# A change to a kernel

A Trainium2 kernel in raw Bass. Each change is traced through the code before it is run; then its result is given, and at the end why.

## The inputs

From the reference program:

~~~python
D_MODEL = 1024
BATCH = 1
SEQ = 256
DEPTH = 2
CTX_LEN = 256
GRID_W = 64
HEAD_DIM = 64
A_Q_HEADS = 6
A_KV_HEADS = 2
F_GROUPS = 4
F_GROUP_CH = 64
C_Q_HEADS = 6
C_KV_HEADS = 2
WINDOW = 128
Q_BLOCK = 128
ROPE_THETA = 10000.0
AXIS_ROT = HEAD_DIM // 2
D_FF = -(-8 * D_MODEL // (3 * 256)) * 256
NORM_EPS = 1e-6
NEG_INF = -1e30
Q_A_W = A_Q_HEADS * HEAD_DIM
KV_A_W = A_KV_HEADS * HEAD_DIM
F_W = F_GROUPS * F_GROUP_CH
Q_C_W = C_Q_HEADS * HEAD_DIM
KV_C_W = C_KV_HEADS * HEAD_DIM
IN_WIDTH = Q_A_W + 2 * KV_A_W + F_W + Q_C_W + 2 * KV_C_W
MIX_WIDTH = Q_A_W + F_W + Q_C_W
RMS_EPS = 1e-6
N_BRANCH = 3
A_HEADS = 6
A_WIDTH = A_HEADS * HEAD_DIM
A_BLOCK = 256
A_TOPK = 3
A_QCHUNK = 32
B_HEADS = 6
B_WIDTH = B_HEADS * HEAD_DIM
B_KV_DIM = HEAD_DIM
B_TOPK = 256
B_IDX_HEADS = 4
B_IDX_DIM = HEAD_DIM
B_QCHUNK = 128
C_GROUPS = ((128, 1), (512, 4), (2048, 16))
C_SLOTS = 4
C_HEADS = C_SLOTS * len(C_GROUPS)
C_WIDTH = C_SLOTS * HEAD_DIM
C_BLOCK = 128
def setup_inputs(seed=0):
    out = dict(first_inputs(seed))
    for name, value in second_inputs(seed + 1).items():
        if name != "x":
            out[name + "_2"] = value
    return out
def setup_inputs(seed=0):
    import zlib
    import numpy as np
    out = dict(_drawn_inputs(seed))
    spreads = {}
    factors = {'b_ada': 2.869,
     'g_mix': 3.531,
     'q_norm': 8.0,
     'k_norm': 8.0,
     'sink': 8.0,
     'norm_g_2': 3.952,
     'final_norm_g_2': 2.824}
    for name, (base, spread) in spreads.items():
        noise = np.random.default_rng([zlib.crc32(name.encode()), seed]).standard_normal(out[name].shape)
        drawn = base * np.exp(spread * noise) if base else spread * noise
        out[name] = jnp.asarray(drawn.astype(out[name].dtype))
    for name, factor in factors.items():
        out[name] = (out[name] * factor).astype(out[name].dtype)
    return out
~~~

## The kernel

This version passes the check below. Parts that the changes do not touch are left out, as marked.

~~~python
from contextlib import ExitStack
import numpy as np
import concourse.bass as bass
from concourse import mybir
ALU = mybir.AluOpType
ACT = mybir.ActivationFunctionType
AX = mybir.AxisListType
F32 = mybir.dt.float32
F32R = mybir.dt.float32r
P = 128
D = 1024
KC = D // P
HD = 64
SEQ = 256
NT = SEQ // P
DEPTH = 2
# ... lines 17 to 25 left out
UNIT = 2048
# ... lines 27 to 32 left out
    def next(self, sem, k=1):
# ... lines 34 to 37 left out
FIRST_BLOCKS = [
    dict(pieces=[(0, 512)], kind="qk", norm=True, chunk=0),
    dict(pieces=[(896, 1408)], kind="qk", norm=False, chunk=4),
    dict(pieces=[(512, 896), (1408, 1536)], kind="v", off=0),
]
FV_A, FV_F, FV_C = 0, 128, 384
SECOND_BLOCKS = [
    dict(pieces=[(1792, 1984), (2432, 2752)], kind="qk", norm=False, chunk=8, dup=True),
    dict(pieces=[(768, 1152), (1984, 2048), (2752, 2756)], kind="v", off=0),
    dict(pieces=[(0, 512)], kind="qk", norm=False, chunk=0),
    dict(pieces=[(512, 768), (1536, 1792)], kind="qk", norm=False, chunk=4),
    dict(pieces=[(2756, 3268)], kind="qk", norm=False, chunk=13),
    dict(pieces=[(3268, 3780)], kind="qk", norm=False, chunk=17),
    dict(pieces=[(3780, 4292)], kind="qk", norm=False, chunk=21),
    dict(pieces=[(4292, 4676)], kind="v", off=452),
    dict(pieces=[(4676, 5060)], kind="v", off=836),
# ... lines 54 to 58 left out
TURN_LAG = (3, 2)
HALF_GATES = [(1, 1) if i in (8, 9, 10, 11, 12) else (0, 1) if i == 18 else (1, 0) for i in range(19)]
GATES_BY = [sum(map(sum, HALF_GATES[0:i + 1])) // 2 for i in range(19)]
# ... lines 62 to 69 stand in the diff
    out = []
    for b, blk in enumerate(blocks):
        w = width(blk["pieces"])
        for t in list(tiles) + list(kv_tiles):
            lo = 384 if t in kv_tiles and blk["kind"] == "qk" else 0
            out.append((b, t, lo, w))
# ... lines 76 to 87 left out
def build_program(nc, a, consts, out):
    ctx = ExitStack()
    with ctx:
        sbuf_top = [SBUF_BASE]
        def sb(name, shape, dt=F32):
            size = 4 * int(np.prod(shape[1:]))
            t = nc.alloc_sbuf_tensor_at(name, shape, dt, offset=sbuf_top[0])
            where[name] = sbuf_top[0]
            sbuf_top[0] += -(-size // 32) * 32
            return t
        def within(name, of, at, shape, dt=F32):
            return nc.alloc_sbuf_tensor_at(name, shape, dt, offset=where[of] + at)
        def sem(name):
            return ctx.enter_context(nc.semaphore(name))
        where = {}
        resid = sb("resid", [P, 2 * NT, D])
        scr = sb("scr", [P, 2 * NT, D])
        hTh = sb("hTh", [P, KC, 4 * P], F32R)
        hTl = sb("hTl", [P, KC, 4 * P], F32R)
# ... lines 107 to 115 stand in the diff
        rope1 = sb("rope1", [P, NT, 128])
        dftC = sb("dftC", [P, 2, P])
        rope2 = sb("rope2", [P, NT, 128])
# ... lines 119 to 124 stand in the diff
        bcols = sb("bcols", [P, 96])
        mod = sb("mod", [P, DEPTH, 6, KC, 2])
        scl = sb("scl", [P, DEPTH, 2, KC, 2])
        modp = sb("modp", [P, 4, 2])
# ... lines 129 to 159 left out
        mmh = within("mmh", "qkT", 0, [P, KC, SEQ], F32R)
        mml = within("mml", "qkT", 8192, [P, KC, SEQ], F32R)
        xn2 = qkT[:, 17 * SEQ:25 * SEQ].rearrange("p (t n) -> p t n", t=2)
        isc = work[:, 0:512].rearrange("p (t n) -> p t n", t=2)
# ... lines 164 to 169 stand in the diff
        mgate = [resid[:, t, x:x + 512] for t in (2, 3) for x in (0, 512)]
        mgate += [gates[:, 1, 0, x:x + 512] for x in (0, 512)]
        mgate += [scr[:, 0, 512:1024], scr[:, 1, 0:512], scr[:, 1, 512:1024]]
        mgate += [dftL[:, t, :] for t in range(NT)] + [constg[:, :]]
        gsil = scr[:, 2:4, :].rearrange("p t (c n) -> p (t c) n", n=SEQ)
        masks2 = gates[:, 0, :, :].rearrange("p b (m t n) -> p (b m) t n", m=2, t=NT)
        grow = gates[:, 1, :, :]
        psum = ctx.enter_context(nc.psum_tensor("psum", [P, 8, 512], F32))
        ps = [psum[:, i, :] for i in range(8)]
        PJ, SC, TP = (0, 1, 2), (3, 4), (5, 6)
        TURN, OUT, BESIDE = (4, 5), 6, 7
        DOWN_LAST = (4, 5, 6, 7, 0, 1, 2, 3)
# ... lines 182 to 194 left out
        def row_order(step, l):
            found = []
# ... lines 197 to 232 left out
        def n_four(l):
            return 4 if l == 0 else 2
# ... lines 235 to 249 left out
        ada_half = sem("ada_half")
        bias_zeroed = sem("bias_zeroed")
        bias_loaded = sem("bias_loaded")
# ... lines 253 to 258 stand in the diff
        mod_ready = sem("mod_ready")
        rstd_ready = sem("rstd_ready")
        xn_ready = sem("xn_ready")
# ... lines 262 to 299 left out
        mix_split = sem("mix_split")
        picks_done = sem("picks_done")
        masks_rounded = sem("masks_rounded")
        mixT_ready = sem("mixT_ready")
# ... lines 304 to 309 left out
        ysum_done = sem("ysum_done")
# ... lines 311 to 325 left out
        X, C = (0, 1), (2, 3)
# ... lines 327 to 344 left out
        def pairs_first(l):
            found = []
# ... lines 347 to 363 left out
        def pairs_second():
            found, last = [], []
# ... lines 366 to 422 left out
        def pairs_until(step, l):
            return att[step, l][-1]["pair"] + 1
# ... lines 425 to 434 left out
        def kview(w, k0, k1, c0, c1):
            return w.rearrange("(k p) n -> p k n", p=P)[:, k0:k1, c0:c1]
# ... lines 437 to 460 left out
        for step, l in program:
            if step in ("ada", "att1"):
# ... lines 463 to 471 left out
                barriers.append(len(splits))
            if step in ("proj1", "proj2"):
                blocks, jobs = (FIRST_BLOCKS, jobs1(l)) if step == "proj1" else (SECOND_BLOCKS, jobs2)
# ... lines 475 to 505 left out
            if step == "ffn":
                nt = len(tiles_of(l))
# ... lines 508 to 512 left out
                for kind, i in order:
                    if kind == "d":
                        plan([(raw3(len(units), 1024), kview(a["w_down"][l], 2 * i, 2 * i + 2, 0, D))],
                             down_done, plan_count.next(down_done, 2 * nt))
                    else:
                        w = a["w_gate"] if kind == "g" else a["w_up"]
# ... lines 519 to 524 stand in the diff
        @block.sync
        def _(sp):
            def load(dst, src, arrived=consts_loaded):
                sp.dma_start(dst, src).then_inc(arrived, 16)
            load(crows[0:8, :], a["c"].rearrange("a (k p) -> (a k) p", p=P), early_loaded)
            load(crows[8:16, :], a["c_ctx"].rearrange("(k p) -> k p", p=P), early_loaded)
            load(ident[:, :], consts["ident"], early_loaded)
# ... lines 532 to 539 stand in the diff
                    sp.wait_ge(*units[u - RING][1])
                if u in behind_ada:
                    sp.wait_ge(ada_half, behind_ada[u])
                for dst, src in loads:
                    sp.dma_start(dst, src).then_inc(unit_loaded[u % RING], 16)
# ... lines 545 to 558 left out
            load(rope1[:, :, :], consts["rope1"])
            load(rope2[:, :, :], consts["rope2"])
            load(wmask[:, :, :], consts["wmask"])
            load(dftL[:, :, :], consts["dftL"])
            load(dftC[:, :, :], consts["dftC"])
            load(qkg[:, 0, :, :], a["q_norm"].partition_broadcast(P))
# ... lines 565 to 570 stand in the diff
                    if l == 1 and u == ffn_first[0][0] + 33 + 6:
                        load_gate_bias(1)
                        sp.dma_start(gates[:, 1, 0, :], a["g_final"].partition_broadcast(P)).then_inc(gains_loaded, 16)
                        sp.dma_start(gates[:, 1, 1, :], a["final_norm_g_2"].partition_broadcast(P))\
                            .then_inc(gains_loaded, 16)
# ... lines 576 to 582 stand in the diff
                        if kind == 2:
                            dst, src = raw3(v, 1024), w_down[:, bass.ds(2 * (i - 1) + 4 * j, 2), :]
# ... lines 585 to 590 stand in the diff
                    sp.wait_ge(gates_free, 1)
                    sp.dma_start(gates[:, 0, :, :], consts["masks2"]).then_inc(masks_loaded, 16)
                load_unit(u)
                u += 1
            for t, hf in ((0, 0), (0, 1), (1, 0), (1, 1)):
                half = slice(512 * hf, 512 * hf + 512)
                dst = out[0].rearrange("(t p) d -> p t d", p=P)[:, t, half]
                if (t, hf) == (1, 0):
                    sp.wait_ge(last_scaled, 1)
                    sp.dma_start(dst, xn2[:, t, half]).then_inc(out_stored, 16)
                    continue
                sp.wait_ge(final_ready, t + hf + 1)
                sp.dma_start(dst, scr[:, t, half]).then_inc(out_stored, 16)
            sp.wait_ge(out_stored, 64)
        @block.tensor
        def _(pe):
            c = Count()
            unit = [0]
# ... lines 609 to 624 left out
            pe.transpose(ps[2][:, 0:16], crows[:, :], ident[0:16, 0:16]).then_inc(setup_pe, 1)
            def ada_sums(la, b, at=None):
# ... lines 627 to 629 left out
                for k in range(KC):
                    if k % 4 == 0:
                        arrive(unit[0] + k // 4)
                    mm = pe.matmul(o[32 * (k % 4):32 * (k % 4) + 32, :], csil[:, k, :],
                                   raw3(unit[0] + k // 4, 512)[:, k % 4, :],
                                   start=(k < 4), stop=(k >= 4), skip_group_check=True)
                    if k % 4 == 3:
                        mm.then_inc(ada_half, 1)
# ... lines 638 to 641 left out
            def ada_spread(la, b, n, row_value, at=2):
# ... lines 643 to 647 left out
                else:
                    for x in range(4):
                        mm = pe.transpose(o[:, P * x:P * x + P], ada_rows(la, b, n)[:, P * x:P * x + P], ident[:, :])
                    mm.then_inc(ada_spread_done, 1)
# ... lines 652 to 658 left out
            def turn_sums(l):
# ... lines 660 to 662 left out
                for n in range(2):
# ... lines 664 to 667 left out
                    for kk, b in enumerate(norm_banks("norm2", l, 0)):
                        o = bank(b) if n == 0 else ps[b]
                        for x in range(2):
                            k = kk + 4 * x
                            mm = pe.transpose(o[:, SEQ * x + P * n:SEQ * x + P * n + P],
                                              resid[:, n, P * k:P * k + P], ident[:, :])
                        if n == 1:
                            mm.then_inc(xnT_done, 1)
                            freed[b] = (hT_ready, row0[0] + rows_place("norm2", l, 0, kk + 4))
            def turn_normed(pairs):
                pe.wait_ge(xn_ready, xn0[0] + 4)
                for kk in pairs:
                    b = AGAIN_BANKS[kk]
                    o = bank(b)
                    for x in range(4):
                        k, n = 2 * kk + x // 2, x % 2
                        mm = pe.transpose(o[:, P * x:P * x + P], xn2[:, n, P * k:P * k + P], ident[:, :])
                    mm.then_inc(xnT_done, 1)
                    freed[b] = (hT_ready, row0[0] + 8 + kk + 1)
            def start_up():
# ... lines 688 to 693 left out
                pe.transpose(ps[4][:, 64:160], brows[:, :], ident[0:96, 0:96]).then_inc(setup_pe, 1)
# ... lines 695 to 721 left out
            def turn_rows(step, l, s, pairs=range(KC // 2), tiles=(0, 1), by_tile=True):
# ... lines 723 to 725 left out
                for n, kk in order:
# ... lines 727 to 733 left out
                    if n == 1:
                        mm.then_inc(xnT_done, 1)
# ... lines 736 to 740 left out
            def narrow(u, k0, k1, rhs, free, at=None, halves=(0, 1)):
# ... lines 742 to 750 left out
                if halves[-1] == 1:
                    mm.then_inc(group_done, 1)
# ... lines 753 to 841 left out
            def attention(steps, second, beside, vals_ready):
                lag = TURN_LAG[second]
                def logits(u):
# ... lines 845 to 852 left out
                    if u["kind"] == "M":
                        for g, (lo, hi, m) in enumerate(u["masks"]):
                            for x in range(2):
                                mm = pe.matmul(o[:, x, g * nk + lo:g * nk + hi], identr[:, :], m,
                                               start=False, stop=True, skip_group_check=True)
                    mm.then_inc(qk_done, 1)
                    for b in u["banks"]:
                        freed[b] = (exp_done, u["exp1"])
                def turn_probs(u):
                    pe.wait_ge(prob_ready, 2 * u["step"] + 2)
                    for n in range(u["turns"]):
# ... lines 864 to 866 left out
                        for x in range(chunks):
                            f = P * (4 * n + x)
                            mm = pe.transpose(o[:, P * x:P * x + P], u["score"][:, f:f + P], ident[:, :])
                        mm.then_inc(turned, 1)
                        freed[at] = (probT_ready, u["turn0"] + n + 1)
                def values(u):
# ... lines 873 to 877 left out
                    for c_ in range(n):
                        for x in range(2):
                            mm = pe.matmul(ps[at][HD * x:HD * x + HD, P * u["n"]:P * u["n"] + P], u["vs"][x][c_],
                                           u["probT"][:, n * x + c_, :], start=c_ == 0, stop=c_ == n - 1,
                                           skip_group_check=True)
                    mm.then_inc(pv_done, 1)
# ... lines 884 to 908 left out
            def fourier_beside(l):
                for t0 in ((0, 2) if l == 0 else (0,)):
                    for cc in range(2):
                        o = bank(BESIDE)
                        for t in range(NT):
                            mm = pe.matmul(o[:, :], v1[:, t0 + t, FV_F + P * cc:FV_F + P * cc + P], dftL[:, t, :],
                                           start=(t == 0), stop=(t == NT - 1))
                        mm.then_inc(four_done, 1)
# ... lines 917 to 937 left out
            def ffn(l):
                tiles = tiles_of(l)
                nt = len(tiles)
                n_col = P * nt
                f0 = ffn_first[l][0]
                s0, p0, a0, y0 = c.now(silu_ready), c.now(prod_done), c.now(actv_ready), c.now(ysum_done)
                def gate_up(u, i, j):
                    for kind in range(2):
                        pe.wait_ge(lo_ready, split_of[u + kind] + 1 + 6 * j)
                        hi, lo = parts(split_of[u + kind], 256)
                        for f in range(2):
# ... lines 949 to 953 left out
                            for k in range(KC):
                                mm = product(ps[b][:, 0:n_col], (hi[:, k, P * f:P * f + P], lo[:, k, P * f:P * f + P]),
                                             (hTh[:, k, 0:n_col], hTl[:, k, 0:n_col]), k == 0, k == KC - 1)
                            mm.then_inc(gu_done, 1)
                def first_gate_up():
                    for s in range(nt // 2):
                        for kind in range(2):
                            have_parts(f0 + kind)
                            hi, lo = parts(split_of[f0 + kind], 256)
                            for f in range(2):
# ... lines 964 to 966 left out
                                for k in range(KC):
                                    if kind == 0 and f == 0:
                                        rows_at("norm1b", l, s, k)
                                    mm = product(ps[2 * kind + f][:, at],
                                                 (hi[:, k, P * f:P * f + P], lo[:, k, P * f:P * f + P]),
                                                 (hTh[:, k, at], hTl[:, k, at]), k == 0, k == KC - 1)
                                if s == nt // 2 - 1:
                                    mm.then_inc(gu_done, 1)
                                if nt == 4 and (s, kind, f) == (0, 1, 0):
                                    turn_rows("norm1b", l, 1, by_tile=False)
                    bank(4)
                def down(u, i, j):
                    pe.wait_ge(lo_ready, split_of[u] + 1 + 6 * j)
                    pe.wait_ge(actv_ready, a0 + 2 * (i + 1) + 4 * j)
                    hi, lo = parts(split_of[u], 1024)
# ... lines 982 to 995 stand in the diff
                                mm = product(ps[b],
                                             (ffh[:, s, f, P * n:P * n + P], ffl[:, s, f, P * n:P * n + P]),
# ... lines 998 to 1012 stand in the diff
                c.next(silu_ready, 22)
                c.next(prod_done, 22)
                c.next(actv_ready, 22)
                v = c.next(ysum_done, 20 * nt)
                for x in range(2 * nt):
                    freed[DOWN_LAST[x]] = (ysum_done, v - 2 * nt + x + 1)
# ... lines 1019 to 1033 left out
            for step, l in program:
# ... lines 1035 to 1064 left out
                if step == "wout1":
                    pe.wait_ge(mix_split, pairs_until("att1", l) - 3)
                    pe.wait_ge(mixT_ready, c.now(mixT_ready) - 1)
                    def last_mixed():
                        pe.wait_ge(mix_split, pairs_until("att1", l))
                        pe.wait_ge(mixT_ready, c.now(mixT_ready))
# ... lines 1071 to 1076 left out
                if step == "merge2":
                    pj[0] = 0
                    for p in range(4):
                        have_parts(unit[0])
                        for br in MERGE_BRANCHES:
                            k0, k1 = ((0, 3), (3, 6), (6, 8))[br]
                            if p == 0:
                                pe.wait_ge(mix_split, pairs_until("att2", l) - (5, 0, 3)[br])
# ... lines 1085 to 1091 left out
        def _(act):
# ... lines 1093 to 1096 left out
            act.activation(csil[:, :, 0:2].rearrange("p k j -> p j k"),
                           cols[:, 0:16].rearrange("p (j k) -> p j k", j=2), ACT.Silu).then_inc(csil_ready, 1)
            rows_from = {t: [(rows_loaded[t // 2], 16)] * 2 for t in X + C}
            def norm_rows(s, step, l):
                for t, hf in row_order(step, l)[s]:
                    if hf is not None:
                        half = slice(512 * hf, 512 * hf + 512)
# ... lines 1104 to 1129 left out
            def proj(blocks, jobs, first, l=0):
# ... lines 1131 to 1134 left out
                ready, fresh = [], []
# ... lines 1136 to 1396 left out
            def ffn(l):
                nt = len(tiles_of(l))
                f0, g0, _ = ffn_first[l]
                a0 = c.now(actv_ready)
                def lead(u, j):
# ... lines 1402 to 1405 left out
                    act.wait_ge(s, v + (8 if s is gu_done else 4 * nt) * j)
                    act.activation(wh[:, w % SPLIT, :], raw[:, u % RING, :], ACT.Copy).then_inc(hi_ready, 1)
                def silu(i, j):
                    for f in range(2):
                        act.wait_ge(gu_done, g0 + 4 * i + f + 1 + 8 * j)
                        if i > 0:
                            act.wait_ge(actv_ready, a0 + 2 * (i - 1) + f + 1 + 4 * j)
                        act.activation(silg[:, f, 0:P * nt], ps[f][:, 0:P * nt], ACT.Silu).then_inc(silu_ready, 1)
                def two(i, j):
                    for e in range(2):
                        u = f0 + 2 + 3 * (i + e - 1)
                        lead(u + 1, j)
                        lead(u + 2, j)
                        silu(i + e, j)
                        lead(u + 3, j)
# ... lines 1421 to 1484 left out
        def _(dve):
            c = Count()
            pj, scn = [0], [0]
            def link(ins):
                ins.then_inc(dve_chain, 1)
                dve.wait_ge(dve_chain, c.next(dve_chain))
            def own(ins, s):
                ins.then_inc(s, 1)
                dve.wait_ge(s, c.next(s))
# ... lines 1494 to 1498 left out
            def rest(u, j):
                w = split_of[u]
                m = splits[w][1]
                dve.wait_ge(hi_ready, w + 1 + 6 * j)
                dve.tensor_tensor(wl[:, w % SPLIT, 0:m], raw[:, u % RING, 0:m], wh[:, w % SPLIT, 0:m].bitcast(F32),
                                  ALU.subtract).then_inc(lo_ready, 1)
            dve.wait_ge(setup_pe, 1)
            own(dve.tensor_copy(cols[:, 0:16], ps[2][:, 0:16]), cols_ready)
            ada_n, spread_at = [0], []
            def ada_take(la, b, at=None):
                n = ada_n[0]
                dve.wait_ge(ada_half, c.next(ada_half, 2))
                if n >= 2:
                    dve.wait_ge(ada_spread_done, spread_at[n - 2])
# ... lines 1513 to 1519 stand in the diff
                    own(dve.tensor_copy(ada_rows(la, b, n), o), ada_row)
                ada_n[0] += 1
            def gate_keep(s, k, hf, at):
                dve.wait_ge(ada_spread_done, c.next(ada_spread_done))
                own(dve.tensor_copy(gates[:, s, k // 3, 512 * hf:512 * hf + 512], ps[at]), ada_kept)
            def ada_keep(la, b, at=2):
# ... lines 1526 to 1535 left out
                if la == 0 and k == 1:
                    half = slice(4 * hf, 4 * hf + 4)
# ... lines 1538 to 1541 left out
                elif b in (3, 9):
                    n, g0 = b // 6, (16, 32)[b // 6]
# ... lines 1544 to 1573 left out
            def norm(streams, which, l, step):
# ... lines 1575 to 1587 left out
                def rows(s, pairs):
                    at = slice(SEQ * s, SEQ * s + SEQ)
                    for kk in pairs:
# ... lines 1591 to 1595 left out
                        else:
# ... lines 1597 to 1599 left out
                            for x in range(2):
                                k = 2 * kk + x
                                dve.tensor_scalar(slot[:, SEQ * x:SEQ * x + SEQ], p_[:, SEQ * x:SEQ * x + SEQ],
                                                  scl[:, l, which, k, s:s + 1], mod[:, l, 3 * which, k, s:s + 1],
                                                  ALU.mult, ALU.add).then_inc(dve_chain, 1)
# ... lines 1605 to 1635 left out
            def low_pairs(pairs, banks, at, scale):
                for kk in pairs:
                    dve.wait_ge(hTh_ready, c.next(hTh_ready, 2))
                    for x in range(2):
                        k = 2 * kk + x
                        ins = dve.scalar_tensor_tensor(
# ... lines 1642 to 1679 left out
            def proj(blocks, jobs, first, l):
                nq = 0
                n_normed = sum(blocks[b].get("norm", False) for b, _, _, _ in jobs)
                for b, t, lo, hi in jobs:
# ... lines 1684 to 1745 left out
                    for n, (s0, s1, dst, pat) in enumerate(segs):
                        def view(x):
                            return x.rearrange(pat["pattern"], v=2, g=3) if pat else x
                        if roped_in:
                            ins = dve.tensor_tensor(dst, view(rcos[:, s, s0:s1]), view(rsin[:, s0:s1]), ALU.add)
# ... lines 1751 to 1775 left out
            def attention(steps, second, splits_at, beside=None):
                def shifts(i):
# ... lines 1778 to 1784 left out
                    if u["sink"] is None:
                        dve.tensor_scalar(shift[:, s, :], smax[:, s, :], -SCALE, None, ALU.mult).then_inc(shift_ready, 1)
# ... lines 1787 to 1792 left out
                def shares(i):
# ... lines 1794 to 1799 left out
                    for x in range(2):
                        p = u["score"][:, x * u["w"]:x * u["w"] + u["w"]]
                        dve.tensor_scalar(p, p, share[:, s, x:x + 1], None, ALU.mult).then_inc(prob_ready, 1)
# ... lines 1803 to 1845 left out
            def beside_first(l):
                yield from ada_beside(ADA_BESIDE[l])
                for n in range(n_four(l)):
                    yield
                    dve.wait_ge(four_lead, c.next(four_lead))
                    cc, n0 = n % 2, P * (n // 2 * 2)
# ... lines 1852 to 1893 left out
            def ffn(l):
                tiles = tiles_of(l)
                nt = len(tiles)
                f0, g0, d0 = ffn_first[l]
                s0, p0, a0, y0 = c.now(silu_ready), c.now(prod_done), c.now(actv_ready), c.now(ysum_done)
                dve.wait_ge(yzero, c.next(yzero))
                w_ = P * nt
                def up(i, j):
                    s = i % 2
                    for f in range(2):
                        dve.wait_ge(gu_done, g0 + 4 * i + 3 + f + 8 * j)
                        dve.wait_ge(silu_ready, s0 + 2 * i + f + 1 + 4 * j)
                        dve.tensor_tensor(silg[:, f, 0:w_], silg[:, f, 0:w_], ps[2 + f][:, 0:w_], ALU.mult)\
                            .then_inc(prod_done, 1)
                        dve.wait_ge(prod_done, p0 + 2 * i + f + 1 + 4 * j)
                        if i > 1:
                            dve.wait_ge(down_done, d0 + 2 * nt * (i - 1) + 4 * nt * j)
                        dve.tensor_copy(ffh[:, s, f, 0:w_], silg[:, f, 0:w_]).then_inc(ffh_done, 1)
# ... lines 1912 to 1926 stand in the diff
                        rest(u + 1, j)
                        rest(u + 2, j)
                        up(i + e, j)
                        rest(u + 3, j)
# ... lines 1931 to 1939 stand in the diff
                        for hf in range(2):
                            x = 2 * n + hf
                            half = slice(512 * hf, 512 * hf + 512)
                            dve.wait_ge(down_done, d0 + 20 * nt + x + 1)
                            y, r = scr[:, t, half], resid[:, t, half]
                            dve.tensor_tensor(y, ps[DOWN_LAST[x]][:, :], gates[:, t // 2, 1, half], ALU.mult)\
                                .then_inc(ysum_done, 1)
                            if t in C:
                                c.next(resid_ready)
                                continue
# ... lines 1950 to 1960 stand in the diff
                        link(dve.tensor_tensor(scr[:, t, :], scr[:, t, :], gates[:, t // 2, 1, :], ALU.mult))
                        link(dve.tensor_tensor(resid[:, t, :], resid[:, t, :], scr[:, t, :], ALU.add))
                rest(u + 1, 0)
                dve.wait_ge(ysum_done, y0 + 18 * nt)
                gate_sums(0, nt // 2)
                rest(u + 2, 0)
                gate_sums(nt // 2, nt)
# ... lines 1968 to 1982 left out
            def index_part(t, h0):
                n = (t + 1) * P
                acc = isc[:, t, 0:n]
# ... lines 1986 to 1991 left out
            def index_picks():
                for t in X:
                    n = (t + 1) * P
                    acc = isc[:, t, 0:n]
# ... lines 1996 to 2026 left out
            def final():
                for t in X:
                    dve.wait_ge(rstd_ready, c.next(rstd_ready))
                    for hf in (1,) if t else (0, 1):
                        half = slice(512 * hf, 512 * hf + 512)
# ... lines 2032 to 2080 left out
        @block.gpsimd
        def _(pool):
            c = Count()
# ... lines 2084 to 2090 stand in the diff
                    t, half = C[n // 2], slice(512 * (n % 2), 512 * (n % 2) + 512)
                    pool.wait_ge(ysum_done, 76 + n + 1)
                    pool.tensor_tensor(resid[:, t, half], resid[:, t, half], scr[:, t, half], ALU.add)\
                        .then_inc(resid_ready, 1)
            def inv_sqrt(step, l):
                for n, order in enumerate(row_order(step, l)):
                    if n and step == "norm1" and l:
                        add_gated()
                    for t, hf in order:
# ... lines 2100 to 2102 left out
                        if hf == 0:
                            pool.tensor_scalar(ss[:, t, 0:1], ss[:, t, 0:1], EPS, None, ALU.add).then_inc(pool_chain, 1)
# ... lines 2105 to 2109 left out
                        pool.tensor_tensor(ss[:, t, 1:2], ss[:, t, 0:1], ss[:, t, 1:2], ALU.add).then_inc(pool_chain, 1)
# ... lines 2111 to 2113 left out
            def both_roots():
# ... lines 2115 to 2120 left out
                for t in X:
                    for hf in range(2):
                        half = slice(512 * hf, 512 * hf + 512)
# ... lines 2124 to 2173 left out
            for step, l in program:
                if step == "norm1":
                    inv_sqrt(step, l)
                    rows[0] += 16 if by_chunk(step, l) else 8
                    if l == 0:
# ... lines 2179 to 2185 stand in the diff
                    pool.wait_ge(hT_ready, rows[0])
                    pool.memset(scr[:, 0:len(tiles_of(l)), :], 0.0).then_inc(yzero, 1)
                if step == "norm2" and l == 0:
                    both_roots()
                elif step in ("norm2", "final"):
# ... lines 2191 to 2199 left out
                if step == "merge2":
                    for p in range(4):
                        pool.wait_ge(evac_dve, c.next(evac_dve, 3) - 1)
                        x, y = branch[:, p % 2, 0, :], branch[:, p % 2, 1, :]
                        pool.tensor_tensor(x, x, y, ALU.add).then_inc(branch_sum, 1)
# ... lines 2205 to 2209 left out
def tables():
# ... lines 2211 to 2236 left out
    two = np.eye(2)
# ... lines 2238 to 2265 left out
~~~

## The check

Each version is built for the chip and then run in the instruction-level simulator with its race detector on. The run must end, and the outputs must be finite and agree with the reference within bounds. A version can fail by a data race, a semaphore race, a deadlock, NaN or inf, wrong values, a read of memory that it has not written, or a refusal by the build. The simulator fills memory that was never written with NaN and refuses most reads of bytes that still belong to an earlier tile.

## Change 1, to the kernel above

~~~diff
--- before.py
+++ after.py
@@ -62,8 +62,25 @@
 MERGE_BRANCHES = (0, 2, 1)
 ADA_HEAD = [(0, b) for b in (0, 2, 1, 3)]
 FIRST_UNITS = (4, 9)
-ADA_BESIDE = [[(0, b) for b in range(4, 12)] + [(1, b) for b in range(4)],
-              [(1, b) for b in range(4, 12)]]
+ADA_BESIDE = [[(0, b) for b in range(4, 10)], [(1, b) for b in (10, 11)]]
+ADA_ROUNDS = [[(0, 10)], [(0, 11)], [(1, 0)], [(1, 1)], [(1, 2)], [(1, 3)], [(1, 4), (1, 5)], [(1, 6), (1, 7)],
+              [(1, 8), (1, 9)]]
+SLOTS = 3
+def streams_of(la, b):
+    return (0, 1) if la == 0 or b < 4 else (0,)
+def ada_plan():
+    rounds, unit, ops, kept = [], 0, 0, 0
+    for r, blocks in enumerate(ADA_ROUNDS):
+        found = []
+        for n, (la, b) in enumerate(blocks):
+            js = streams_of(la, b)
+            mine = dict(la=la, b=b, js=js, accs=[n + j for j in js], unit=unit, op=ops)
+            unit += 2
+            ops += 2 * 4 * len(js)
+            mine["ready"] = [ops - len(js) + 1 + x for x in range(len(js))]
+            found.append(mine)
+        rounds.append(found)
+    return rounds
 def width(pieces):
     return sum(b - a for a, b in pieces)
 def proj_jobs(blocks, tiles, kv_tiles=()):
@@ -107,9 +124,9 @@
         raw = sb("raw", [P, RING, UNIT])
         wh = sb("wh", [P, SPLIT, UNIT], F32R)
         wl = sb("wl", [P, SPLIT, UNIT], F32R)
-        vals = sb("vals", [P, 2440])
         qkT = sb("qkT", [P, 25 * SEQ])
         work = sb("work", [P, 5376])
+        vals = sb("vals", [P, 2440])
         ident = sb("ident", [P, P])
         identr = sb("identr", [P, P], F32R)
         sel = sb("sel", [P, 2 + 2 * P])
@@ -119,6 +136,7 @@
         wmask = sb("wmask", [P, NT, SEQ])
         dftL = sb("dftL", [P, NT, 512])
         gates = sb("gates", [P, 2, 2, D])
+        ones = sb("ones", [P, P])
         brows = sb("brows", [96, P])
         cols = sb("cols", [P, 72])
         csil = sb("csil", [P, KC, 32])
@@ -164,6 +182,9 @@
         itmp = work[:, 512:768]
         hval = work[:, 0:1536].rearrange("p (s n) -> p s n", s=3)
         diag = qkT[:, 16 * SEQ:18 * SEQ].rearrange("p (t n) -> p t n", n=P)
+        accs = qkT[:, 18 * SEQ:22 * SEQ].rearrange("p (a n) -> p a n", a=2)
+        ada_slot = [x.rearrange("p (k n) -> p k n", n=512) for x in (qkT[:, 0:UNIT], qkT[:, UNIT:2 * UNIT],
+                                                                      vals[:, 0:UNIT])]
         wtmp = work[:, 1536:2048]
         branch = work[:, 0:3072].rearrange("p (s g n) -> p s g n", s=2, g=3)
         constg = within("constg", "rope1", 0, [P, 2 * SEQ])
@@ -253,6 +274,12 @@
         ada_row = sem("ada_row")
         ada_spread_done = sem("ada_spread_done")
         ada_kept = sem("ada_kept")
+        slot_loaded = [sem(f"slot_loaded{s}") for s in range(SLOTS)]
+        ada_summed = sem("ada_summed")
+        sums_turned = sem("sums_turned")
+        sums_kept = sem("sums_kept")
+        broadcast_loaded = sem("broadcast_loaded")
+        ones_set = sem("ones_set")
         early_loaded = sem("early_loaded")
         lists_loaded = sem("lists_loaded")
         rows_loaded = [sem(f"rows_loaded{s}") for s in range(2)]
@@ -519,6 +546,18 @@
                         plan([(raw3(len(units), 256), kview(w[l], 0, 8, 256 * i, 256 * i + 256))],
                              gu_done, plan_count.next(gu_done, 2))
         barriers.append(len(splits))
+        ada_rounds = ada_plan()
+        def ada_ops_until(v):
+            for m in sum(ada_rounds, []):
+                if m["unit"] <= v < m["unit"] + 2:
+                    return m["op"] + 4 * len(m["js"]) * (v - m["unit"] + 1)
+        def sums_place(la, b, j):
+            half = slice(512 * (b % 2), 512 * (b % 2) + 512)
+            return gates[:, j, b // 6, half] if b // 2 in (2, 5) else None
+        def down_bank(l, i, x):
+            if i >= 9:
+                return DOWN_LAST[x]
+            return 4 + x % 4 if l else 5 + x % 3
         def loaded(u):
             return unit_loaded[u % RING], sum(16 * len(units[v][0]) for v in range(u % RING, u + 1, RING))
         block = ctx.enter_context(nc.Block())
@@ -532,8 +571,20 @@
             load(resid[:, 0:2, :], a["x"][0].rearrange("(t p) d -> p t d", p=P), rows_loaded[0])
             def load_gate_bias(l):
                 sp.wait_ge(bias_zeroed, l + 1)
-                for n, k in enumerate((2, 5)):
-                    load(gates[0:2, 0, n, :], a["b_ada"][l, D * k:D * k + D].partition_broadcast(2), bias_loaded)
+                k = (2, 5)[l]
+                load(gates[0:2, 0, l, :], a["b_ada"][l, D * k:D * k + D].partition_broadcast(2), bias_loaded)
+            def load_ada_units(r, n0, n1):
+                units_of_round = [(m, hf) for m in ada_rounds[r] for hf in range(2)]
+                for m, hf in units_of_round[n0:n1]:
+                    v = m["unit"] + hf
+                    if v == 0:
+                        sp.wait_ge(mix_split, pairs_until("att1", 0))
+                        sp.wait_ge(mixT_ready, n_four(0))
+                    if v >= SLOTS:
+                        sp.wait_ge(ada_summed, ada_ops_until(v - SLOTS))
+                    b = m["b"]
+                    sp.dma_start(ada_slot[v % SLOTS], kview(a["w_ada"][m["la"]], 4 * hf, 4 * hf + 4, 512 * b, 512 * b + 512))\
+                        .then_inc(slot_loaded[v % SLOTS], 16)
             def load_unit(u):
                 loads, _ = units[u]
                 if u >= RING:
@@ -565,6 +616,8 @@
             load(qkg[:, 1, :, :], a["k_norm"].partition_broadcast(P))
             load(snk[:, :], a["sink"].rearrange("l h -> (l h)").partition_broadcast(P))
             load_gate_bias(0)
+            for s in range(2):
+                load(gates[:, s, 1, :], a["b_ada"][0, 5 * D:6 * D].partition_broadcast(P), broadcast_loaded)
             for l in range(DEPTH):
                 f0 = ffn_first[l][0]
                 while u < f0 + 2:
@@ -576,7 +629,7 @@
                     load_unit(u)
                     u += 1
                 w_gate, w_up, w_down = (a[x][l].rearrange("(k p) n -> p k n", p=P) for x in ("w_gate", "w_up", "w_down"))
-                with sp.Fori(0, 5) as j:
+                def two_rounds(j):
                     for n in range(6):
                         i, kind, v = 1 + n // 3, n % 3, u + n
                         sp.wait_ge(lo_ready, split_of[v - RING] + 1 + 6 * j)
@@ -585,6 +638,20 @@
                         else:
                             dst, src = raw3(v, 256), (w_gate, w_up)[kind][:, :, bass.ds(256 * i + 512 * j, 256)]
                         sp.dma_start(dst, src).then_inc(unit_loaded[v % RING], 16)
+                        if l == 0 and i + 2 * j <= len(ADA_ROUNDS):
+                            if kind == 0:
+                                load_ada_units(i + 2 * j - 1, 0, SLOTS)
+                            if kind == 2:
+                                load_ada_units(i + 2 * j - 1, SLOTS, 4)
+                            if kind == 2 and (i, j) == (2, 0):
+                                sp.wait_ge(ysum_done, 1)
+                                load(gates[:, 0, 0, :], a["b_ada"][1, 2 * D:3 * D].partition_broadcast(P), broadcast_loaded)
+                if l == 0:
+                    for j in range(5):
+                        two_rounds(j)
+                else:
+                    with sp.Fori(0, 5) as j:
+                        two_rounds(j)
                 u += 30
             while u < len(units):
                 if u == ffn_first[1][0] + 35:
@@ -982,14 +1049,16 @@
                     for n, t in enumerate(tiles):
                         for hf in range(2):
                             x = 2 * n + hf
-                            b = 4 + x % 4
-                            if i >= 9:
-                                b = DOWN_LAST[x]
+                            b = down_bank(l, i, x)
                             if i == 9 and x < 4:
-                                pe.wait_ge(ysum_done, y0 + 16 * nt + 2 * nt - 4 + x + 1)
+                                if l == 0 and x == 0:
+                                    pe.wait_ge(sums_kept, 2 * len(ADA_ROUNDS))
+                                pe.wait_ge(ysum_done, y0 + 18 * nt if l == 0 else y0 + 16 * nt + 2 * nt - 4 + x + 1)
                             elif i == 9:
                                 pe.wait_ge(*((silu_ready, s0 + 22) if b < 2 else (prod_done, p0 + 22)))
-                            elif i < 9 and (x >= 4 or i > 0):
+                            elif l == 0 and i < 9 and (x >= 3 or i > 0):
+                                pe.wait_ge(ysum_done, y0 + 2 * nt * i + max(x - 2, 0) + 4 * nt * j)
+                            elif l and i < 9 and (x >= 4 or i > 0):
                                 pe.wait_ge(ysum_done, y0 + 2 * nt * i + x - 3 + 4 * nt * j)
                             for f in range(2):
                                 s = i % 2
@@ -998,15 +1067,38 @@
                                              (hi[:, f, 512 * hf:512 * hf + 512], lo[:, f, 512 * hf:512 * hf + 512]),
                                              f == 0 and i != 10, f == 1 and i != 9)
                             mm.then_inc(down_done, 1)
+                def turn_sums_of(r, which):
+                    m, x = [(m, x) for m in ada_rounds[r] for x in range(len(m["js"]))][which]
+                    pe.wait_ge(ada_summed, m["ready"][x])
+                    if r or which:
+                        pe.wait_ge(sums_kept, 2 * r + which)
+                    acc = accs[:, m["accs"][x], :]
+                    if m["b"] // 2 in (2, 5):
+                        pe.matmul(ps[4], ones[:, :], acc, start=True, stop=True).then_inc(sums_turned, 1)
+                        return
+                    for q in range(4):
+                        mm = pe.transpose(ps[4][:, P * q:P * q + P], acc[:, P * q:P * q + P], ident[:, :])
+                    mm.then_inc(sums_turned, 1)
                 def two(i, j):
                     for e in range(2):
                         u = f0 + 2 + 3 * (i + e - 1)
                         gate_up(u, i + e, j)
+                        beside = l == 0 and i + e + 2 * j <= len(ADA_ROUNDS)
+                        if beside:
+                            turn_sums_of(i + e + 2 * j - 1, 0)
                         down(u + 2, i + e - 1, j)
+                        if beside:
+                            turn_sums_of(i + e + 2 * j - 1, 1)
                 first_gate_up()
+                if l == 0:
+                    pe.wait_ge(ones_set, 1)
                 two(1, 0)
-                with pe.Fori(0, 3) as j:
-                    two(3, j)
+                if l == 0:
+                    for j in range(3):
+                        two(3, j)
+                else:
+                    with pe.Fori(0, 3) as j:
+                        two(3, j)
                 two(9, 0)
                 down(f0 + 32, 10, 0)
                 unit[0] = f0 + 33
@@ -1513,7 +1605,7 @@
                 spread_at.append((spread_at[-1] if spread_at else 0) + (2 if la == 0 and b // 2 in (2, 5) else 1))
                 o = ps[n % 2 if at is None else at]
                 if b // 2 in (2, 5):
-                    dve.wait_ge(bias_loaded, 32 * (la + 1))
+                    dve.wait_ge(bias_loaded, 16 * (la + 1))
                     own(dve.tensor_tensor(adar[:, n % 2, :], o, gates[:, 0, b // 6, 512 * (b % 2):512 * (b % 2) + 512],
                                           ALU.add), ada_row)
                 else:
@@ -1912,15 +2004,65 @@
                         dve.wait_ge(ffh_done, p0 + 2 * i + f + 1 + 4 * j)
                         dve.tensor_tensor(ffl[:, s, f, 0:w_], silg[:, f, 0:w_], ffh[:, s, f, 0:w_].bitcast(F32),
                                           ALU.subtract).then_inc(actv_ready, 1)
-                def add_down(i, j):
+                def add_down(i, j, x0=0, x1=8):
                     for n, t in enumerate(tiles):
                         for hf in range(2):
                             x = 2 * n + hf
+                            if not x0 <= x < x1:
+                                continue
                             dve.wait_ge(down_done, d0 + 2 * nt * i + x + 1 + 4 * nt * j)
                             if i > 0:
                                 dve.wait_ge(ysum_done, y0 + 2 * nt * (i - 1) + x + 1 + 4 * nt * j)
                             y = scr[:, t, 512 * hf:512 * hf + 512]
-                            dve.tensor_tensor(y, ps[4 + x % 4], y, ALU.add).then_inc(ysum_done, 1)
+                            dve.tensor_tensor(y, ps[down_bank(l, i, x)], y, ALU.add).then_inc(ysum_done, 1)
+                def sum_rows(r):
+                    for m in ada_rounds[r]:
+                        n_op = m["op"]
+                        for k in range(KC):
+                            v = m["unit"] + k // 4
+                            if k % 4 == 0:
+                                dve.wait_ge(slot_loaded[v % SLOTS], 16 * (v // SLOTS + 1))
+                            for x, j in enumerate(m["js"]):
+                                acc, row = accs[:, m["accs"][x], :], ada_slot[v % SLOTS][:, k % 4, :]
+                                if k == 0:
+                                    if r:
+                                        dve.wait_ge(sums_turned, 2 * r)
+                                    dve.tensor_scalar(acc, row, csil[:, k, j:j + 1], None, ALU.mult).then_inc(ada_summed, 1)
+                                else:
+                                    dve.wait_ge(ada_summed, n_op - len(m["js"]) + 1)
+                                    dve.scalar_tensor_tensor(out=acc, in0=row, scalar=csil[:, k, j:j + 1], in1=acc,
+                                                             op0=ALU.mult, op1=ALU.add).then_inc(ada_summed, 1)
+                                n_op += 1
+                def keep_sums(r, which):
+                    m, x = [(m, x) for m in ada_rounds[r] for x in range(len(m["js"]))][which]
+                    la, b, j = m["la"], m["b"], m["js"][x]
+                    k, hf = b // 2, b % 2
+                    dve.wait_ge(sums_turned, 2 * r + which + 1)
+                    if k in (2, 5):
+                        dve.wait_ge(broadcast_loaded, 48 if la else 32)
+                        place = sums_place(la, b, j)
+                        own(dve.tensor_tensor(place, ps[4], place, ALU.add), sums_kept)
+                        return
+                    link(dve.tensor_reduce(modp[:, :, j:j + 1], ps[4].rearrange("p (n q) -> p n q", n=4), AX.X, ALU.add))
+                    row = 48 * la + 4 * b
+                    own(dve.tensor_tensor(mod[:, la, k, 4 * hf:4 * hf + 4, j:j + 1], modp[:, :, j:j + 1],
+                                          bcols[:, row:row + 4].unsqueeze(2), ALU.add), sums_kept)
+                    if b in (3, 9) and j == m["js"][-1]:
+                        n, g0, to = b // 6, (16, 32)[b // 6], len(m["js"])
+                        own(dve.scalar_tensor_tensor(
+                            out=scl[:, la, n, :, 0:to], in0=mod[:, la, k, :, 0:to], scalar=1.0,
+                            in1=cols[:, g0 + 8 * la:g0 + 8 * la + 8].unsqueeze(2).broadcast_to([P, KC, to]),
+                            op0=ALU.add, op1=ALU.mult), mod_ready)
+                def one_beside(u, i):
+                    rest(u + 1, 0)
+                    sum_rows(i - 1)
+                    rest(u + 2, 0)
+                    up(i, 0)
+                    keep_sums(i - 1, 0)
+                    add_down(i - 1, 0, 0, 3)
+                    rest(u + 3, 0)
+                    add_down(i - 1, 0, 3, 8)
+                    keep_sums(i - 1, 1)
                 def two(i, j):
                     for e in range(2):
                         u = f0 + 2 + 3 * (i + e - 1)
@@ -1931,9 +2073,13 @@
                         add_down(i + e - 1, j)
                 rest(f0 + 2, 0)
                 up(0, 0)
-                two(1, 0)
-                with dve.Fori(0, 3) as j:
-                    two(3, j)
+                if l == 0:
+                    for i in range(1, 9):
+                        one_beside(f0 + 2 + 3 * (i - 1), i)
+                else:
+                    two(1, 0)
+                    with dve.Fori(0, 3) as j:
+                        two(3, j)
                 def gated_down(tiles_):
                     for n in tiles_:
                         t = tiles[n]
@@ -1950,11 +2096,14 @@
                             dve.wait_ge(ysum_done, y0 + 18 * nt + x + 1)
                             own(dve.tensor_tensor(r, r, y, ALU.add), resid_ready)
                 u = f0 + 2 + 3 * 8
-                rest(u + 1, 0)
-                rest(u + 2, 0)
-                up(9, 0)
-                rest(u + 3, 0)
-                add_down(8, 0)
+                if l == 0:
+                    one_beside(u, 9)
+                else:
+                    rest(u + 1, 0)
+                    rest(u + 2, 0)
+                    up(9, 0)
+                    rest(u + 3, 0)
+                    add_down(8, 0)
                 u += 3
                 def gate_sums(n0, n1):
                     for t in tiles[n0:n1]:
@@ -2084,7 +2233,8 @@
             pool.memset(csil[:, :, :], 0.0).then_inc(setup_pool, 1)
             pool.memset(zero[:, :], 0.0).then_inc(setup_pool, 1)
             pool.memset(mhalf[:, :], -0.5).then_inc(setup_pool, 1)
-            pool.memset(gates[:, 0, :, :], 0.0).then_inc(bias_zeroed, 1)
+            pool.memset(gates[:, 0, 0, :], 0.0).then_inc(bias_zeroed, 1)
+            pool.memset(ones[:, :], 1.0).then_inc(ones_set, 1)
             pool.wait_ge(setup_pool, 3)
             def add_gated():
                 for n in range(4):
@@ -2179,7 +2329,7 @@
                         pool.wait_ge(consts_loaded, 16 * N_LATER)
                     else:
                         pool.wait_ge(resid_ready, 8)
-                        pool.memset(gates[:, 0, :, :], 0.0).then_inc(bias_zeroed, 1)
+                        pool.memset(gates[:, 0, 1, :], 0.0).then_inc(bias_zeroed, 1)
                 if step == "norm1b":
                     inv_sqrt(step, l)
                     rows[0] += 2 * len(tiles_of(l))
~~~

### Trace

1. Hunks in order.
- Constants: ADA_BESIDE shrinks to (0,4..9) and (1,10),(1,11); nine ADA_ROUNDS, `SLOTS = 3`, `ada_plan`.
- SBUF: `vals` moves behind `work`; `ones` is added (512 B per partition); `accs` is qkT words 4608..5632; `ada_slot` is qkT 0..2048, qkT 2048..4096 and vals 0..2048.
- Semaphores: slot_loaded x3, ada_summed, sums_turned, sums_kept, broadcast_loaded, ones_set.
- Helpers: `ada_ops_until`, `sums_place`, `down_bank` (banks 5,6,7 in layer 0).
- SP: one bias load per layer, ada loads in the ffn loop, broadcast biases; the layer 0 loop is unrolled.
- PE: new down waits, `turn_sums_of` into ps[4], unrolling.
- DVE: bias wait 16*(la+1), split add_down, sum_rows, keep_sums, one_beside.
- Pool: memsets of half of gates[:,0], and `ones`.

2. Plan numbers. Round 0 is (0,10), js (0,1), units 0,1, op 0, ops 16, ready [15,16]. Rounds 0..5 have one block of two streams each: units 0..11, ops 0..96. Round 6 is (1,4) and (1,5), one stream each: units 12..15, ops 8 per block, accs [0] and [1]. Every round yields exactly two results, so the `2 * r + which` values hold in all nine rounds; the last sums_kept is 18, and `2 * len(ADA_ROUNDS)` is 18.

3. sum_rows. For k=1, x=0 in round 0, n_op=2 and the wait is `n_op - len(m["js"]) + 1` = 1, the previous write of acc 0. For x=1 it is 2, the previous write of acc 1. For one stream, n_op=97 waits for 97. The Trainium skill says a DVE read-after-write needs a semaphore even on one engine, and each has one. Overwriting acc at k=0 waits sums_turned 2r, both PE reads of the round before.

4. Slots. Unit 3 reloads slot 0 and waits ada_ops_until(0) = 0+4*2*1 = 8, all DVE reads of unit 0. Unit 14 waits ada_ops_until(11) = 80+16 = 96. The DVE wait is 16*(v//3+1), one semaphore per slot with one DMA in flight, so the partial-increment trap for DMAs that share a semaphore does not arise.

5. Can the slot loads overwrite live attention data? v=0 waits `mix_split` at pairs_until("att1", 0) and `mixT_ready` at n_four(0)=4. PE's last_mixed waits for the same mix_split total. Those mark the end of attention and Fourier work, hence of the qkT and v1 reads. Slots 0 and 1 are also mmh and mml. Does wout1 of layer 0 read those after mix_split? They hold SEQ=256 columns, while layer 0 has four tiles, 512 columns, the width of hTh; so mmh cannot hold layer 0's mix. The wout1 operand lines are left out. `diag` ends at word 4608, where accs begins. xn2 overlaps accs, but its printed uses belong to norm2 and the end.

6. Where ffh, ffl and silg lie is left out. They need 2048+2048+1024 = 5120 words, which work (5376) could hold; the text does not settle it, nor why vals moved.

7. SP progress. With u = f0+2: n=0 loads gate 1, then ada units 0,1; n=3 loads gate 2, then ada 2,3; unit 3 needs DVE at sum_rows(0), which follows rest(f0+3), loaded at n=1. At n=5, SP waits ysum_done 1, from add_down(0) in one_beside 1. That needs units up to f0+4 and turn_sums_of(0,0), all already served. In round 6, i=7: unit 15 is issued after kind 2 and waits for unit 12, consumed once rest of up 7 is done; up 7 was loaded at kind 1. No cycle.

8. PE against DVE. PE: gate_up(i), turn(r,0), down(i-1), turn(r,1). DVE: rest, sum_rows, rest, up(i), keep(r,0), add 0..2, rest(u+3), add 3..7, keep(r,1). down x=3 reuses bank 5 and waits ysum 8i+1, the add of x=0; x=7 waits 8i+5, the add of x=4, the earlier user of bank 6. For i=1, x=0 waits 8, all of the prior round. A middle trip, i=3, j=1 in two: down index 2, base 16+16 = 32, that is round 4. turn(r,1) waits sums_kept 2r+1, which DVE gives before add_down. rest(u+3) needs only ACT's lead after silu(i). It moves.

9. Bank 4. The first use follows `bank(4)` in first_gate_up. Later writes wait sums_kept, raised only after the DVE read of ps[4]. At i=9, bank 4 is down's again: PE waits sums_kept 18 and ysum 18*4 = 72, all nine add_downs. PE writes bank 4 while DVE reads 5..7, distinct banks, so no collision.

10. Arithmetic. acc[p,n] is the sum over k of w[p,k,n] times csil[p,k,j]; the sum over p remains. For gates `ones` times acc spreads it over all partitions, and the broadcast bias is added: gates[:,j,1] for b=10,11, gates[:,0,0] for (1,4),(1,5). For mod, four transposes and a reduction over 128 give [P,4]; bcols 48*la+4*b matches 128-row chunks. scl uses the g0 values of the old code. mod_ready's order stays (0,2),(0,3),(0,9),(1,3),(1,9).

11. Gates. `gates[:, s, 1, :]` is first written by the broadcast DMA; Pool's first memset now touches only gates[:,0,0]. For (0,4),(0,5) the bias is in gates[0:2,0,0], bias_loaded 16. For (1,10),(1,11) it is gates[0:2,0,1], zeroed after resid_ready 8, loaded with k=5, wait 32. Layer 1's attention gate in gates[:,0,0] survives, as that memset leaves it alone. Its bias load waits ysum_done 1, behind layer 0's attention gating, whose results feed this ffn.

12. broadcast_loaded: could the third DMA meet a wait for 32? It is issued after ysum_done 1; DVE passed 32 in keep_sums(0,0) before add_down(0). The wait for 48 covers all three.

13. Operands. ones and accs are F32 and N=512 is one bank. keep_sums has a single PSUM input per instruction. `ones_set` is waited on before the first use. csil reached DVE's past through ada_half. The reduce writes `modp[:, :, j:j+1]`, [P,4,1], from a [P,4,128] view; the element counts agree, though the builder's shape rule is not printed.

14. Layer 1 keeps its old waits and Fori; ACT keeps Fori in both layers with the same counts, so the unrolled engines see the same semaphore values. The shorter ADA_BESIDE runs through generators partly left out.

15. Weighing: no fault follows from the printed lines. The riskiest new access is the ada DMA into qkT and vals during ffn 0, closed by `sp.wait_ge(mix_split, pairs_until("att1", 0))` with mixT_ready. What remains open is the hidden aliasing of the ffn buffers around the moved vals. The forecast is a pass, with a race over those bytes as the main alternative.

Verdict before the run: it passes the check (chance of passing: 72 in 100).

### Result

The version passed the check. It also gave the right result on a Trainium2 chip.

## Why change 1 passed

A near version deadlocked:

~~~text
DeadlockException: Deadlock detected!
simulate(): machine quiescent with 51 timeline(s) still parked — deadlock:
  core 0 I-10499: parked on SemWait { wait: SyncWait { sync_type: semaphore, id: 145, ant_name: Some("resid_ready"), wait_mode: sem_ge_imm, wait_value: Some(1), wait_reg: None }, receive_overhead_ns: 8 }
  core 0 I-13386: parked on SemWait { wait: SyncWait { sync_type: semaphore, id: 181, ant_name: Some("down_done"), wait_mode: sem_ge_imm, wait_value: Some(81), wait_reg: None }, receive_overhead_ns: 7 }
[cut]
~~~

From that version to this one:

~~~diff
--- before.py
+++ after.py
@@ -1057,7 +1057,7 @@
                             elif i == 9:
                                 pe.wait_ge(*((silu_ready, s0 + 22) if b < 2 else (prod_done, p0 + 22)))
-                            elif l == 0 and (x >= 3 or i > 0):
+                            elif l == 0 and i < 9 and (x >= 3 or i > 0):
                                 pe.wait_ge(ysum_done, y0 + 2 * nt * i + max(x - 2, 0) + 4 * nt * j)
-                            elif l and (x >= 4 or i > 0):
+                            elif l and i < 9 and (x >= 4 or i > 0):
                                 pe.wait_ge(ysum_done, y0 + 2 * nt * i + x - 3 + 4 * nt * j)
                             for f in range(2):
~~~

The place most easily broken is the last call, `down(f0 + 32, 10, 0)`. It continues the accumulation that index 9 left open: `f == 0 and i != 10, f == 1 and i != 9`. It uses the same `DOWN_LAST` banks, so it needs no wait for DVE to empty a bank.

In the near version the layer 0 branch had no `i < 9`, so index 10 fell into it. With nt = 4, x = 0 waited for `ysum_done` at y0 + 2·4·10 = y0 + 80. The nine add_downs raise it only to y0 + 72. The other eight increments come from `gated_down`, which first waits `down_done` at `d0 + 20 * nt + x + 1`. For x = 0 and d0 = 0 that is 81, the wait the message prints. Indices 0 to 9 give 80, so number 81 is the product PE was holding back. The message does not name the engines; DVE at 81 and PE at `ysum_done` is the likely pair. The parked `resid_ready` wait is likely downstream.

`elif l == 0 and i < 9 and (x >= 3 or i > 0):` keeps index 10 free of that wait; the layer 1 branch carries the same guard. The rule comes from the code: a wait must not ask for increments that depend on the waiting instruction's own result.

The trace in hindsight. The forecast was right. Steps 7 to 9 decided it, with the slots, banks and counts of indices 0 to 9 recounted correctly, 72 at index 9 included. The real risk was not traced: step 8 runs indices 1 and 4 and step 9 runs 9, but `down(f0 + 32, 10, 0)` appears nowhere, so `i < 9` was never shown to matter. Steps 5 and 6 rested on left-out lines about the wout1 operands and the ffn buffers, step 13 on an unprinted shape rule of the reduce, and step 14 on generators partly left out. The pass settles the aliasing around `vals` and the reduce's shape for the checker's run, and the chip gave the right result too.

To carry over. When a wait inside an unrolled accumulation is split by layer or bank rule, evaluate it at the final index too, and check that the counter can reach the value without the result of the waiting instruction.
